# A change to a kernel

A Trainium2 kernel in Tile for eight cores. Each change is traced through the code before it is run; then its result is given, and at the end why.

## The inputs

From the reference program:

~~~python
D_MODEL = 1024
BATCH = 1
SEQ = 1024
DEPTH = 1
PLE_DIM = 256
N_DIFF_HEADS = 8
DIFF_HEAD_DIM = 64
DIFF_V_DIM = 2 * DIFF_HEAD_DIM
N_RET_HEADS = 4
RET_KEY_DIM = 128
RET_VAL_DIM = 2 * RET_KEY_DIM
D_FF = 4 * D_MODEL
Q_BLOCK = 128
RET_CHUNK = 128
EPS = 1e-6
DIFF_QK_W = N_DIFF_HEADS * 2 * DIFF_HEAD_DIM
DIFF_V_W = N_DIFF_HEADS * DIFF_V_DIM
RET_QK_W = N_RET_HEADS * RET_KEY_DIM
RET_V_W = N_RET_HEADS * RET_VAL_DIM
IN_SPLITS = (DIFF_QK_W, DIFF_QK_W, DIFF_V_W,
             RET_QK_W, RET_QK_W, RET_V_W, RET_V_W,
             D_MODEL, D_MODEL)
D_IN = sum(IN_SPLITS)
kernel_name = "hybrid_diffattn_retention_gated_block"
_drawn_inputs = setup_float32
def setup_float32(seed: int = 0) -> dict:
    key = jax.random.key(0)
    ks = jax.random.split(key, 24)
    f32 = jnp.float32
    nrm = lambda k, shape, s: (jax.random.normal(k, shape, f32) * s)
    gain = lambda k, shape: 1.0 + 0.02 * jax.random.normal(k, shape, f32)
    L = DEPTH
    return {
        "x": nrm(ks[0], (BATCH, SEQ, D_MODEL), 1.0),
        "p": nrm(ks[1], (DEPTH, BATCH, SEQ, PLE_DIM), 1.0),
        "g_mix": gain(ks[2], (L, D_MODEL)),
        "w_in": nrm(ks[3], (L, D_MODEL, D_IN), D_MODEL ** -0.5),
        "lam_q1": nrm(ks[4], (L, DIFF_HEAD_DIM), 0.1),
        "lam_k1": nrm(ks[5], (L, DIFF_HEAD_DIM), 0.1),
        "lam_q2": nrm(ks[6], (L, DIFF_HEAD_DIM), 0.1),
        "lam_k2": nrm(ks[7], (L, DIFF_HEAD_DIM), 0.1),
        "g_diff_sub": gain(ks[8], (L, DIFF_V_DIM)),
        "g_ret_sub": gain(ks[9], (L, N_RET_HEADS, RET_VAL_DIM)),
        "w_branch_diff": nrm(ks[10], (L, DIFF_V_W, D_MODEL), DIFF_V_W ** -0.5),
        "w_branch_ret": nrm(ks[11], (L, RET_V_W, D_MODEL), RET_V_W ** -0.5),
        "w_out": nrm(ks[12], (L, D_MODEL, D_MODEL), D_MODEL ** -0.5),
        "g_mlp": gain(ks[13], (L, D_MODEL)),
        "w_ff1": nrm(ks[14], (L, D_MODEL, D_FF), D_MODEL ** -0.5),
        "w_ff2": nrm(ks[15], (L, D_FF, D_MODEL), D_FF ** -0.5),
        "g_ple": gain(ks[16], (L, D_MODEL)),
        "w_ple_gate": nrm(ks[17], (L, D_MODEL, D_MODEL), D_MODEL ** -0.5),
        "w_ple": nrm(ks[18], (L, PLE_DIM, D_MODEL), PLE_DIM ** -0.5),
        "g_final": gain(ks[19], (D_MODEL,)),
    }
def setup_float32(seed=0):
    import zlib
    import numpy as np
    out = dict(_drawn_inputs(seed))
    spreads = {}
    factors = {'g_mix': 2.93,
     'lam_k1': 4.391,
     'lam_q2': 4.605,
     'g_diff_sub': 178.721,
     'g_ret_sub': 75.953,
     'g_mlp': 10.022,
     'g_ple': 200.0,
     'g_final': 22.994,
     'p': 8.0,
     'w_ple_gate': 8.0,
     'w_ple': 8.0}
    for name, (base, spread) in spreads.items():
        noise = np.random.default_rng([zlib.crc32(name.encode()), seed]).standard_normal(out[name].shape)
        drawn = base * np.exp(spread * noise) if base else spread * noise
        out[name] = __import__('jax').numpy.asarray(drawn.astype(out[name].dtype))
    for name, factor in factors.items():
        out[name] = (out[name] * factor).astype(out[name].dtype)
    return out
def setup_inputs():
    return {k: jnp.asarray(v).astype(jnp.bfloat16) for k, v in setup_float32(0).items()}
~~~

## The kernel

This version passes the check below.

~~~python
import numpy as np
from contextlib import ExitStack
import concourse.bass as bass
import concourse.tile as tile
from concourse import mybir
from concourse.libnrt import PhysicalAddress, get_dma_mask_from_physical, logical_to_physical_core_id
F32 = mybir.dt.float32
F16 = mybir.dt.float16
BF16 = mybir.dt.bfloat16
ACT = mybir.ActivationFunctionType
ALU = mybir.AluOpType
GROUPS = [list(range(8))]
EPS = 1e-6
P = 128
NT = 8
def input_shard_spec():
    return {}
def _tables():
    f = np.float64
    ident = np.eye(P, dtype=np.float16)
    q = np.arange(P)[:, None].astype(f)
    u = np.arange(1024)[None, :].astype(f)
    bias = np.zeros((8, P, 1024), np.float16)
    for h in range(8):
        slope = 2.0 ** (-(h + 1))
        dist = q + 896 - u
        bias[h] = np.where(dist >= 0, -slope * dist, -60000.0).astype(np.float16)
    m = np.arange(P).astype(f)
    dm = np.zeros((8, P, P), np.float16)
    cst = np.zeros((8, P, 2), np.float32)
    qd = np.zeros((8, P, P), np.float32)
    for c in range(8):
        g = np.log(1.0 - 2.0 ** (-5.0 - (c // 2)))
        dm[c] = np.where(m[None, :] >= m[:, None], np.exp(-g * (m[:, None] + 1)), 0.0)
        cst[c, :, 0] = np.exp(g * (P - 1 - m))
        cst[c, :, 1] = np.exp(g * P)
        qd[c] = 128 ** -0.5 if c % 2 else np.exp(g * (m + 1))[None, :]
    return ident, bias, dm, cst, qd
def kernel(tc, ins, outs):
    nc = tc.nc
    out = outs[0]
    ident_np, bias_np, dm_np, cst_np, qd_np = _tables()
    ident_d = nc.inline_tensor(ident_np, name="ident_tab")
    bias_d = nc.inline_tensor(bias_np, name="bias_tab")
    dm_d = nc.inline_tensor(dm_np, name="dm_tab")
    cst_d = nc.inline_tensor(cst_np, name="cst_tab")
    qd_d = nc.inline_tensor(qd_np, name="qd_tab")
    pid = nc.sync.partition_id()
    w_in = ins["w_in"]
    with ExitStack() as st:
        const = st.enter_context(tc.sbuf_pool(name="const", bufs=1))
        ring = st.enter_context(tc.sbuf_pool(name="ring", bufs=13))
        small = st.enter_context(tc.sbuf_pool(name="small", bufs=4))
        attn_stack = ExitStack()
        attn = attn_stack.enter_context(tc.sbuf_pool(name="attn", bufs=1))
        ps_stack = ExitStack()
        sps = ps_stack.enter_context(tc.psum_pool(name="sps", bufs=2))
        mm = ps_stack.enter_context(tc.psum_pool(name="mm", bufs=2))
        at = ps_stack.enter_context(tc.psum_pool(name="at", bufs=1))
        def slot(shape, dt=BF16):
            return ring.tile(shape, dt, name="w", tag="w")
        issued = []
        def weights(out, in_):
            if len(issued) > 2:
                nc.sync.value_load(issued[-3][0:1, 0, 0:2].bitcast(mybir.dt.int32))
            nc.sync.dma_start(out=out, in_=in_)
            issued.append(out)
        def load_cols(src):
            r = []
            for j in range(src.shape[1] // 512):
                t = slot([P, NT, 512])
                for k in (0, 4):
                    weights(out=t[:, k:k + 4, :], in_=src[k * P:(k + 4) * P, j * 512:(j + 1) * 512]
                                      .rearrange("(k p) c -> p k c", p=P))
                r.append(t)
            return r
        def w_sec(dst, off):
            nc.sync.dma_start(
                out=dst, in_=w_in[0, :, bass.ds(off, P)].rearrange("(k p) c -> p k c", p=P)
            )
        head = pid // 2
        ident = const.tile([P, P], F16, name="ident")
        xs = [slot([P, 4, 1024]) for _ in range(2)]
        def load_x(t):
            nc.sync.dma_start(out=xs[t // 4][:, t % 4, :], in_=ins["x"][0, t * P:(t + 1) * P, :])
        load_x(0)
        load_x(1)
        nc.sync.dma_start(out=ident[:], in_=ident_d[:, :])
        load_x(2)
        load_x(3)
        gmix = const.tile([8, P], BF16, name="gmix")
        nc.sync.dma_start(out=gmix[:], in_=ins["g_mix"][0, :].rearrange("(k p) -> k p", p=P))
        wq = slot([P, NT, 384])
        w_sec(wq[:, :, 0:128], pid * 128)
        w_sec(wq[:, :, 128:256], pid * 128 + 1024)
        for t in range(4, 8):
            load_x(t)
        w_sec(wq[:, :, 256:384], pid * 128 + 2048)
        biasT = attn.tile([P, 1024], F16, name="biasT")
        nc.sync.dma_start(out=biasT[:], in_=bias_d[bass.ds(pid, 1), :, :].rearrange("o p f -> p (o f)"))
        lamt = const.tile([P, 4, 64], BF16, name="lamt")
        for j, n in enumerate(("lam_q1", "lam_k1", "lam_q2", "lam_k2")):
            nc.sync.dma_start(out=lamt[:, j, :], in_=ins[n][0, :].partition_broadcast(P))
        wr = slot([P, NT, 128])
        w_sec(wr[:], head * 128 + (pid - head * 2) * 512 + 3072)
        qd = attn.tile([P, P], F32, name="qd")
        nc.sync.dma_start(out=qd[:], in_=qd_d[bass.ds(pid, 1), :, :].rearrange("o p f -> p (o f)"))
        wv = slot([P, NT, 256])
        w_sec(wv[:, :, 0:128], pid * 128 + 4096)
        w_sec(wv[:, :, 128:256], pid * 128 + 5120)
        dmT = attn.tile([P, P], F16, name="dmT")
        nc.sync.dma_start(out=dmT[:], in_=dm_d[bass.ds(pid, 1), :, :].rearrange("o p f -> p (o f)"))
        cst = const.tile([P, 2], F32, name="cst")
        nc.sync.dma_start(out=cst[:], in_=cst_d[bass.ds(pid, 1), :, :].rearrange("o p f -> p (o f)"))
        kdec, cdec = cst[:, 0:1], cst[:, 1:2]
        grow = const.tile([24, P], BF16, name="grow")
        for j, n in enumerate(("g_mlp", "g_ple", "g_final")):
            src = ins[n][:] if n == "g_final" else ins[n][0, :]
            nc.sync.dma_start(out=grow[j * 8:(j + 1) * 8, :], in_=src.rearrange("(k p) -> k p", p=P))
        gcol = const.tile([P, 2], BF16, name="gcol")
        nc.sync.dma_start(
            out=gcol[:, 1:2],
            in_=ins["g_ret_sub"].rearrange("l h v -> (l h v)")[bass.ds(pid * 128, 128)].rearrange("(p o) -> p o", o=1),
        )
        nc.sync.dma_start(out=gcol[:, 0:1], in_=ins["g_diff_sub"][0, :].rearrange("(p o) -> p o", o=1))
        hT = ring.tile([P, 2, NT, 512], F16, name="hT", tag="hT", bufs=1)
        misc = slot([P, 2, 1024])
        xown, pown = misc[:, 0, :], misc[:, 1, 0:256]
        nc.sync.dma_start(out=xown, in_=ins["x"][0, bass.ds(pid * 128, 128), :])
        nc.sync.dma_start(out=pown, in_=ins["p"][0, 0, bass.ds(pid * 128, 128), :])
        wga = load_cols(w_in[0, :, 6144:7168])
        wgr = load_cols(w_in[0, :, 7168:8192])
        wpl = const.tile([P, 2, 1024], BF16, name="wpl")
        nc.sync.dma_start(out=wpl[:], in_=ins["w_ple"][0, :, :].rearrange("(k p) c -> p k c", p=P))
        wbd = load_cols(ins["w_branch_diff"][0, :, :])
        wbr = load_cols(ins["w_branch_ret"][0, :, :])
        wo = load_cols(ins["w_out"][0, :, :])
        wf1 = load_cols(ins["w_ff1"][0, :, :])
        wf2 = {}
        for b, fh in ((0, 0), (1, 0), (0, 1), (1, 1), (2, 0), (2, 1), (3, 0), (3, 1)):
            t = wf2[b, fh] = slot([P, 16, 256])
            for k in (0, 8):
                r0 = fh * 2048 + k * P
                weights(out=t[:, k:k + 8, :], in_=ins["w_ff2"][0, r0:r0 + 1024, b * 256:(b + 1) * 256]
                                  .rearrange("(k p) c -> p k c", p=P))
        wpg = load_cols(ins["w_ple_gate"][0, :, :])
        nc.scalar.preload_act_table_set("natural_log_exp_and_others")
        G_MLP, G_PLE, G_RET, X3 = 1.0 / 16, 1.0 / 256, 1.0 / 4096, 1.0 / 16
        eps = const.tile([P, 4], F32, name="eps")
        for j, v in enumerate((EPS, EPS * G_MLP ** 2, EPS * G_PLE ** 2, EPS * G_RET ** 2)):
            nc.vector.memset(eps[:, j:j + 1], v)
        mhalf = const.tile([P, 1], F32, name="mhalf")
        nc.vector.memset(mhalf[:], -0.5)
        ones = const.tile([P, P], BF16, name="ones")
        nc.vector.memset(ones[:], 1.0)
        identb = const.tile([P, P], BF16, name="identb")
        nc.vector.tensor_copy(identb[:], ident[:])
        warm = attn.tile([P, 512], BF16, name="warm", tag="gr", bufs=1)
        nc.vector.memset(warm[:], 0.0)
        wps = mm.tile([P, 512], F32, name="wps", tag="mm")
        for _ in range(16):
            nc.tensor.matmul(wps[:], warm[:, 0:128], warm[:], start=True, stop=True)
        gc32 = const.tile([P, 2], F32, name="gc32")
        lprod = const.tile([P, 2, 64], F32, name="lprod")
        lsum = const.tile([P, 2], F32, name="lsum")
        lexp = const.tile([P, 2], F32, name="lexp")
        neglam = const.tile([P, 1], F32, name="neglam")
        gT = const.tile([P, 4, NT], F32, name="gT")
        def rsqrt(r):
            nc.gpsimd.tensor_tensor(r, r, mhalf[:], ALU.pow)
        def rstd_wide(r, ss, n, j=0):
            nc.scalar.activation(r, ss, ACT.Ln, scale=(1.0, G_MLP ** 2, (G_PLE / X3) ** 2, G_RET ** 2)[j] / n, bias=eps[:, j:j + 1])
            return nc.scalar.activation(r, r, ACT.Exp, scale=-0.5)
        qz = attn.tile([P, 2, 1024], F16, name="qz")
        nc.gpsimd.memset(qz[64:128, 0, :], 0.0)
        nc.gpsimd.memset(qz[0:64, 1, :], 0.0)
        kT = attn.tile([P, 1024], F16, name="kT")
        vv = attn.tile([P, NT, P], F16, name="vv")
        qkr = attn.tile([P, 2, 1024], F16, name="qkr")
        qrT, krT = qkr[:, 0, :], qkr[:, 1, :]
        vr = attn.tile([P, NT, P], F16, name="vr")
        def mean_sq(xt, on_dve):
            sq = attn.tile([P, 1024], BF16, name="sq", tag="pe", bufs=4)
            ss = small.tile([P, 1], F32, name="ss")
            if on_dve:
                nc.vector.tensor_tensor_reduce(out=sq[:], in0=xt, in1=xt, scale=1.0 / 1024, scalar=0.0,
                                               op0=ALU.mult, op1=ALU.add, accum_out=ss[:])
            else:
                nc.scalar.activation(sq[:], xt, ACT.Square, scale=1.0 / 32, accum_out=ss[:])
            r = small.tile([P, 1], F32, name="r")
            nc.gpsimd.tensor_scalar(r[:], ss[:], EPS, None, ALU.add)
            rsqrt(r[:])
            return r
        def h_pairs():
            h2 = [attn.tile([P, 2, 1024], F16, name="h", tag="lg", bufs=3) for _ in range(2)]
            return [h2[t // 2][:, t % 2, :] for t in range(4)]
        def scaled(h, c, t, r):
            nc.vector.tensor_scalar(h, xs[c][:, t, :], r[:], None, ALU.mult)
        def gains(src, j0, n):
            pg = at.tile([P, 32], BF16, name="pg", tag="pa")
            nc.tensor.transpose(pg[:, 0:n * 8], src[:], identb[0:n * 8, 0:n * 8])
            nc.vector.tensor_copy(gT[:, j0:j0 + n, :], pg[:, 0:n * 8].rearrange("p (j k) -> p j k", k=NT))
        def turned(c, hs):
            for k2 in range(4):
                pool, tag = ((mm, "mm"), (at, ("pa", "po")[k2 // 2]))[k2 % 2]
                pt = pool.tile([P, 2, 512], F16, name="pt", tag=tag)
                for k in range(2):
                    for t in range(4):
                        nc.tensor.transpose(pt[:, k, t * P:(t + 1) * P],
                                            hs[t][:, (k2 * 2 + k) * P:(k2 * 2 + k + 1) * P], ident[:])
                for k in range(2):
                    kk = k2 * 2 + k
                    if k2 % 2 == 0 or kk == 7:
                        nc.vector.tensor_scalar(hT[:, c, kk, :], pt[:, k, :], gT[:, 0, kk:kk + 1], None, ALU.mult)
                    else:
                        nc.scalar.activation(hT[:, c, kk, :], pt[:, k, :], ACT.Copy, scale=gT[:, 0, kk:kk + 1])
        def projT(w, j, c):
            ps = mm.tile([P, 512], F32, name="ps", tag="mm")
            for k in range(NT):
                nc.tensor.matmul(ps[:], w[:, k, j * P:(j + 1) * P], hT[:, c, k, :],
                                 start=(k == 0), stop=(k == NT - 1))
            return ps
        def proj_q(c):
            cs = slice(c * 512, (c + 1) * 512)
            ps = projT(wq, 0, c)
            nc.scalar.activation(qz[0:64, 0, cs], ps[0:64, :], ACT.Copy, scale=0.125)
            nc.vector.tensor_scalar(qz[64:128, 1, cs], ps[64:128, :], 0.125, None, ALU.mult)
        def proj_k(c):
            ps = projT(wq, 1, c)
            nc.scalar.copy(kT[:, c * 512:(c + 1) * 512], ps[:])
        def proj_v(c):
            ps = mm.tile([P, 4, P], F32, name="ps", tag="mm")
            for t in range(4):
                for k in range(NT):
                    nc.tensor.matmul(ps[:, t, :], hT[:, c, k, t * P:(t + 1) * P], wq[:, k, 256:384],
                                     start=(k == 0), stop=(k == NT - 1))
            nc.vector.tensor_copy(vv[:, c * 4:c * 4 + 4, :], ps[:])
        yaT = attn.tile([P, NT, P], F16, name="yaT")
        def att_scores(i):
            n = (i + 1) * P
            l2 = small.tile([P, 2], F32, name="l2")
            pexp = []
            for c in range(2):
                lg = attn.tile([P, 1024], F32, name="lg", tag="lg", bufs=3)
                last = 3.0e38
                for n0 in range(0, n, 512):
                    n1 = min(n, n0 + 512)
                    sc = sps.tile([P, 512], F32, name="sc", tag="sc")
                    nc.tensor.matmul(sc[:, :n1 - n0], qz[:, c, i * P:(i + 1) * P], kT[:, n0:n1], start=True, stop=True)
                    mx = small.tile([P, 1], F32, name="mx", bufs=6)
                    nc.vector.tensor_tensor_reduce(
                        out=lg[:, n0:n1], in0=sc[:, :n1 - n0], in1=biasT[:, 1024 - n + n0:1024 - n + n1], scale=-1.0,
                        scalar=last, op0=ALU.add, op1=ALU.min, accum_out=mx[:])
                    last = mx[:]
                pe = attn.tile([P, 1024], F16, name="pe", tag="pe", bufs=4)
                nc.scalar.activation(pe[:, :n], lg[:, :n], ACT.Exp, scale=-1.0, bias=mx[:], accum_out=l2[:, c:c + 1])
                pexp.append(pe)
            return pexp, l2
        def att_out(i, pexp, l2):
            n = (i + 1) * P
            rec = small.tile([P, 2], F32, name="rec")
            nc.vector.reciprocal(rec[:], l2[:])
            p0, p1 = pexp
            dg = attn.tile([P, 2, P], F16, name="dg", tag="dg", bufs=2)
            nc.vector.tensor_scalar(dg[:, 0, :], ident[:], rec[:, 0:1], None, ALU.mult)
            nc.vector.tensor_scalar(dg[:, 1, :], ident[:], rec[:, 1:2], neglam[:], ALU.mult, ALU.mult)
            aT = attn.tile([P, NT, P], F16, name="aT", tag="aT", bufs=2)
            for k0 in range(0, i + 1, 4):
                k1 = min(k0 + 4, i + 1)
                pool, tag = ((at, "pa"), (mm, "rt"))[k0 // 4]
                pa = pool.tile([P, 4, P], F32, name="pa", tag=tag)
                for k in range(k0, k1):
                    for c, pe in enumerate((p0, p1)):
                        nc.tensor.matmul(pa[:, k - k0, :], pe[:, k * P:(k + 1) * P], dg[:, c, :], start=(c == 0), stop=(c == 1))
                nc.scalar.copy(aT[:, k0:k1, :], pa[:, 0:k1 - k0, :])
            po = at.tile([P, 2, P], F32, name="po", tag="po")
            for k in range(i + 1):
                nc.tensor.matmul(po[:, 0, :], vv[:, k, :], aT[:, k, :], start=(k == 0), stop=(k == i))
            sq2 = attn.tile([P, P], BF16, name="sq2", tag="sq2", bufs=2)
            nc.scalar.activation(sq2[:], po[:, 0, :], ACT.Square)
            nc.tensor.matmul(po[:, 1, :], ones[:], sq2[:], start=True, stop=True)
            rb = attn.tile([P, P], F32, name="rb", tag="rb", bufs=2)
            rstd_wide(rb[:], po[:, 1, :], 128)
            nc.vector.scalar_tensor_tensor(yaT[:, i, :], po[:, 0, :], gc32[:, 0:1], rb[:], ALU.mult, ALU.mult)
        pend = []
        def attention(i):
            if i < NT:
                pend.append((i, *att_scores(i)))
            if i == NT or len(pend) > 1:
                att_out(*pend.pop(0))
        msg = attn.tile([P, NT, 128], F32, name="msg")
        yrT, ssr = msg[:, :, 0:64].bitcast(F16), msg[:, :, 64:128].bitcast(BF16)
        R = attn.tile([P, NT, P], F32, name="R")
        def sigmoid(ps):
            e = attn.tile([P, 512], F32, name="e", tag="e", bufs=2)
            nc.scalar.activation(e[:], ps, ACT.Exp, scale=-1.0)
            nc.vector.tensor_scalar(e[:], e[:], 1.0e30, 1.0, ALU.min, ALU.add)
            nc.scalar.activation(e[:], e[:], ACT.Ln)
            return e
        def proj_ret(c):
            cs = slice(c * 512, (c + 1) * 512)
            ps = mm.tile([P, 4, P], F32, name="ps", tag="mm")
            for t in range(4):
                for k in range(NT):
                    nc.tensor.matmul(ps[:, t, :], hT[:, c, k, t * P:(t + 1) * P], wv[:, k, 0:128],
                                     start=(k == 0), stop=(k == NT - 1))
            nc.scalar.copy(vr[:, c * 4:c * 4 + 4, :], ps[:])
            ps = projT(wv, 1, c)
            gr = attn.tile([P, 512], F16, name="gr", tag="gr", bufs=1)
            nc.vector.tensor_scalar(gr[:], ps[:], gc32[:, 1:2], None, ALU.mult)
            e = sigmoid(ps[:])
            nc.scalar.activation(e[:], e[:], ACT.Exp, scale=-1.0)
            nc.vector.tensor_tensor(sil[:, cs], gr[:], e[:], ALU.mult)
        def proj_qk():
            mine = attn.tile([P, 1024], F16, name="mine", tag="mine", bufs=1)
            peer = attn.tile([P, 1024], F16, name="peer", tag="peer", bufs=1)
            for c in range(2):
                ps = projT(wr, 0, c)
                nc.vector.tensor_tensor(mine[:, c * 512:(c + 1) * 512].rearrange("p (j r) -> p j r", j=4),
                                        ps[:].rearrange("p (j r) -> p j r", j=4),
                                        qd[:].unsqueeze(1).broadcast_to([P, 4, P]), ALU.mult)
            with tc.collective(replica_groups=GROUPS, shared_outs=[peer[:]], sems=1, stream="pair") as cc:
                for arm in tc.SwitchCoreId([mybir.EngineType.Pool], n=256):
                    rank = arm.logical % 8
                    me, to = (logical_to_physical_core_id(arm.logical - rank + q, arm.node_id_4, trn_type="TRN2")
                              for q in (rank, rank ^ 1))
                    addr = PhysicalAddress.from_phys(to, node_id=arm.node_id_4)
                    cc.remote_dma(peer[:], mine[:], remote_sem=cc.sems[0], pid=addr.pnc, routing_id=addr.rid,
                                  dma_engine_mask=get_dma_mask_from_physical(me, to))
                    cc.wait_inc(cc.sems[0], bin(get_dma_mask_from_physical(to, me)).count("1"), acquire=[peer[:]])
            me = nc.gpsimd.partition_id()
            nc.gpsimd.tensor_copy(qkr[:, bass.ds(me % 2, 1), :], mine[:].unsqueeze(1))
            nc.gpsimd.tensor_copy(qkr[:, bass.ds(1 - me % 2, 1), :], peer[:].unsqueeze(1))
        def retention(c):
            ps = mm.tile([P, 4, P], F32, name="ps", tag="rt")
            pk = mm.tile([P, 4, P], F16, name="pk", tag="rt")
            for j in range(4):
                cs = slice((c * 4 + j) * P, (c * 4 + j + 1) * P)
                nc.tensor.matmul(ps[:, j, :], krT[:, cs], qrT[:, cs], start=True, stop=True)
            for j in range(4):
                cs = slice((c * 4 + j) * P, (c * 4 + j + 1) * P)
                nc.tensor.transpose(pk[:, j, :], krT[:, cs], ident[:])
            s16 = attn.tile([P, 4, P], F16, name="s16", tag="s16", bufs=2)
            nc.vector.tensor_tensor(s16[:], ps[:], dmT[:].unsqueeze(1).broadcast_to([P, 4, P]), ALU.mult)
            kd = attn.tile([P, 4, P], F16, name="kd", tag="kd", bufs=2)
            nc.scalar.activation(kd[:], pk[:], ACT.Copy, scale=kdec)
            pr = mm.tile([P, 4, P], F32, name="pr", tag="rt")
            for j in range(4):
                nc.tensor.matmul(pr[:, j, :], kd[:, j, :], vr[:, c * 4 + j, :], start=True, stop=True)
            for j in range(4):
                i = c * 4 + j
                if i == NT - 1:
                    break
                if i == 0:
                    nc.vector.tensor_copy(R[:, 1, :], pr[:, 0, :])
                else:
                    nc.vector.scalar_tensor_tensor(R[:, i + 1, :], R[:, i, :], cdec, pr[:, j, :], ALU.mult, ALU.add)
            rs = slice(c * 4 + 1, min(c * 4 + 5, NT))
            nc.vector.tensor_copy(R16[:, rs, :], R[:, rs, :])
            po = mm.tile([P, 4, P], F32, name="po", tag="rt")
            for j in range(4):
                i = c * 4 + j
                cs = slice(i * P, (i + 1) * P)
                nc.tensor.matmul(po[:, j, :], vr[:, i, :], s16[:, j, :], start=True, stop=(i == 0))
                if i > 0:
                    nc.tensor.matmul(po[:, j, :], R16[:, i, :], qrT[:, cs], start=False, stop=True)
            c4 = slice(c * 4, c * 4 + 4)
            sq4 = attn.tile([P, 4, P], BF16, name="sq4", tag="sq4", bufs=1)
            nc.scalar.activation(sq4[:], po[:], ACT.Square)
            nc.vector.tensor_tensor(yrT[:, c4, :], po[:], sil[:, c * 512:(c + 1) * 512].rearrange("p (j r) -> p j r", j=4), ALU.mult)
            p2 = mm.tile([P, 4, P], F32, name="p2", tag="rt")
            nc.tensor.matmul(p2[:], ones[:], sq4[:], start=True, stop=True)
            nc.scalar.copy(ssr[:, c4, :], p2[:])
        def a2a(*pairs):
            with tc.collective(replica_groups=GROUPS, shared_outs=[d[:] for d, _ in pairs], sems=len(pairs)) as cc:
                for sem, (dst, src) in zip(cc.sems, pairs):
                    inc = cc.remote_dma_broadcast_einops(dst[:], src[:], remote_sem=sem, rearrange="R p S f -> S p R f")
                    cc.wait_inc(sem, inc, acquire=[dst[:]])
        xT = const.tile([P, NT, P], BF16, name="xT")
        hown = attn.tile([P, NT, P], F16, name="hown")
        pT = const.tile([P, 2, P], F16, name="pT")
        xg = const.tile([P, NT, P], F16, name="xg")
        def own_rows():
            pt = mm.tile([P, NT, P], BF16, name="ptx", tag="rt")
            for k in range(NT):
                nc.tensor.transpose(pt[:, k, :], xown[:, k * P:(k + 1) * P], identb[:])
            nc.vector.tensor_copy(xT[:], pt[:])
            me = nc.gpsimd.partition_id()
            nc.gpsimd.tensor_copy(hown[:].unsqueeze(1), hT[:, bass.ds(me // 4, 1), :, bass.ds((me % 4) * P, P)])
            p16 = attn.tile([P, 256], F16, name="p16")
            nc.vector.tensor_copy(p16[:], pown)
            ppt = mm.tile([P, 2, P], F16, name="ppt", tag="rt")
            for k in range(2):
                nc.tensor.transpose(ppt[:, k, :], p16[:, k * P:(k + 1) * P], ident[:])
            nc.vector.tensor_copy(pT[:], ppt[:])
            nc.gpsimd.tensor_tensor(xg[:], xT[:], gT[:, 1, :].unsqueeze(2).broadcast_to([P, NT, P]), ALU.mult)
        def ple_rows():
            for hf in range(2):
                ps = bank()
                for k in range(2):
                    nc.tensor.matmul(ps[:], pT[:, k, :], wpl[:, k, hf * 512:(hf + 1) * 512], start=(k == 0), stop=(k == 1))
                nc.scalar.activation(hp[:, hf * 512:(hf + 1) * 512], ps[:], ACT.Copy, scale=0.5 * X3)
        with tc.manual_schedule(engines={mybir.EngineType.DVE, mybir.EngineType.Activation, mybir.EngineType.Pool}):
            h0, h1 = h_pairs(), h_pairs()
            rs = [mean_sq(xs[0][:, t, :], t == 1) for t in range(4)]
            scaled(h0[0], 0, 0, rs[0])
            scaled(h0[1], 0, 1, rs[1])
            gains(gmix, 0, 1)
            scaled(h0[2], 0, 2, rs[2])
            scaled(h0[3], 0, 3, rs[3])
            turned(0, h0)
            rs = [mean_sq(xs[1][:, 0, :], False), mean_sq(xs[1][:, 1, :], True)]
            proj_q(0)
            rs.append(mean_sq(xs[1][:, 2, :], False))
            scaled(h1[0], 1, 0, rs[0])
            scaled(h1[1], 1, 1, rs[1])
            proj_k(0)
            rs.append(mean_sq(xs[1][:, 3, :], False))
            scaled(h1[2], 1, 2, rs[2])
            proj_v(0)
            scaled(h1[3], 1, 3, rs[3])
            turned(1, h1)
        gains(grow, 1, 3)
        nc.vector.tensor_scalar(gT[:, 1, :], gT[:, 1, :], G_MLP, None, ALU.mult)
        nc.vector.tensor_scalar(gT[:, 2, :], gT[:, 2, :], G_PLE / X3, None, ALU.mult)
        nc.vector.tensor_scalar(gc32[:, 0:1], gcol[:, 0:1], 0.8, None, ALU.mult)
        nc.vector.tensor_scalar(gc32[:, 1:2], gcol[:, 1:2], G_RET, None, ALU.mult)
        for j in range(2):
            nc.vector.tensor_tensor(lprod[:, j, :], lamt[:, 2 * j, :], lamt[:, 2 * j + 1, :], ALU.mult)
        nc.vector.reduce_sum(lsum[:], lprod[:], axis=mybir.AxisListType.X)
        nc.scalar.activation(lexp[:], lsum[:], ACT.Exp)
        nc.vector.scalar_tensor_tensor(neglam[:], lexp[:, 1:2], -0.2, lexp[:, 0:1], ALU.add, ALU.subtract)
        attention(0)
        attention(1)
        proj_q(1)
        proj_k(1)
        proj_v(1)
        attention(2)
        attention(3)
        proj_qk()
        R16 = attn.tile([P, NT, P], F16, name="R16", tag="mine", bufs=1)
        sil = attn.tile([P, 1024], F16, name="sil", tag="peer", bufs=1)
        own_rows()
        attention(4)
        attention(5)
        proj_ret(0)
        attention(6)
        retention(0)
        attention(7)
        proj_ret(1)
        attention(8)
        retention(1)
        rmsg = ring.tile([P, NT, 128], F32, name="rmsg", tag="hT", bufs=1)
        yaA = const.tile([P, NT, P], F16, name="yaA")
        yrR, ssA = rmsg[:, :, 0:64].bitcast(F16), rmsg[:, :, 64:128].bitcast(BF16)
        a2a((yaA, yaT), (rmsg, msg))
        sg = const.tile([P, 2, NT, P], F16, name="sg")
        for a, w in ((0, wga), (1, wgr)):
            for hf in range(2):
                ps = mm.tile([P, 4, P], F32, name="ps", tag="mm")
                for j in range(4):
                    for k in range(NT):
                        nc.tensor.matmul(ps[:, j, :], w[hf][:, k, j * P:(j + 1) * P], hown[:, k, :],
                                         start=(k == 0), stop=(k == NT - 1))
                e = sigmoid(ps[:].rearrange("p j r -> p (j r)"))
                nc.scalar.activation(sg[:, a, hf * 4:hf * 4 + 4, :], e[:].rearrange("p (j r) -> p j r", j=4), ACT.Exp, scale=-1.0)
        ps_stack.close()
        attn_stack.close()
        late = st.enter_context(tc.sbuf_pool(name="late", bufs=1, reuse_waits="tile"))
        rp = st.enter_context(tc.psum_pool(name="rp", bufs=8, reuse_waits="tile"))
        def bank():
            return rp.tile([P, 512], F32, name="b", tag="b")
        def stage(w, rhs, evict, ks=6):
            pss = [bank() for _ in range(4)]
            for lo, hi in ((0, ks), (ks, NT)):
                for n in range(4):
                    for k in range(lo, hi):
                        nc.tensor.matmul(pss[n][:, 0:P], w[0][:, k, n * P:(n + 1) * P], rhs[:, k, :],
                                         start=(k == 0), stop=(k == NT - 1))
                    if hi == NT:
                        evict(n, pss[n][:, 0:P])
            for n in range(4, 8):
                ps = bank()
                for k in range(NT):
                    nc.tensor.matmul(ps[:, 0:P], w[1][:, k, (n - 4) * P:(n - 3) * P], rhs[:, k, :],
                                     start=(k == 0), stop=(k == NT - 1))
                evict(n, ps[:, 0:P])
        gB = late.tile([P, 1024], BF16, name="gB")
        nc.sync.dma_start(out=gB[:], in_=ins["g_final"][:].partition_broadcast(P))
        order = ExitStack()
        order.enter_context(tc.manual_schedule(engines={mybir.EngineType.PE, mybir.EngineType.Activation, mybir.EngineType.DVE}))
        mr = late.tile([P, NT, P], F32, name="mr")
        m16 = late.tile([P, NT, P], F16, name="m16")
        hp = late.tile([P, 1024], F16, name="hp")
        later = []
        def flush(keep=0):
            while len(later) > keep:
                later.pop(0)()
        ssH = late.tile([P, 4, P], F32, name="ssH")
        def ev_diff(n, ps):
            nc.vector.tensor_tensor(mr[:, n, :], ps, sg[:, 0, n, :], ALU.mult)
            if n == 3:
                for h in (0, 2):
                    nc.vector.tensor_tensor(ssH[:, h:h + 2, :], ssA[:, 2 * h:2 * h + 4:2, :], ssA[:, 2 * h + 1:2 * h + 4:2, :], ALU.add)
                    rstd_wide(ssH[:, h:h + 2, :], ssH[:, h:h + 2, :], 256, 3)
            if n in (4, 6):
                h = n - 4
                yh = yrR[:, 2 * h:2 * h + 4, :].rearrange("p (h o) r -> p h o r", o=2)
                nc.vector.tensor_tensor(yh, yh, ssH[:, h:h + 2, :].unsqueeze(2).broadcast_to([P, 2, 2, P]), ALU.mult)
        def ev_ret(n, ps):
            t = late.tile([P, P], F32, name="t", tag="t", bufs=3)
            nc.vector.tensor_tensor(t[:], ps, sg[:, 1, n, :], ALU.mult)
            flush()
            later.append(lambda: nc.vector.tensor_tensor(m16[:, n, :], t[:], mr[:, n, :], ALU.add))
        stage(wbd, yaA, ev_diff)
        ple_rows()
        stage(wbr, yrR, ev_ret, 4)
        flush()
        x1T = late.tile([P, NT, P], F32, name="x1T")
        x1g = late.tile([P, NT, P], F16, name="x1g")
        ss1 = bank()
        def ev_out(n, ps):
            nc.vector.scalar_tensor_tensor(x1g[:, n, :], ps, gT[:, 1, n:n + 1], xg[:, n, :], ALU.mult, ALU.add)
            nc.vector.tensor_tensor(x1T[:, n, :], ps, xT[:, n, :], ALU.add)
            sq = late.tile([P, P], BF16, name="sqb", tag="sqb", bufs=8)
            nc.scalar.activation(sq[:], x1T[:, n, :], ACT.Square)
            if n >= 4:
                flush(2)
            later.append(lambda: nc.tensor.matmul(ss1[:, 0:P], ones[:], sq[:], start=(n == 0), stop=(n == NT - 1)))
        stage(wo, m16, ev_out)
        fT = late.tile([P, 32, P], F16, name="fT")
        r1 = late.tile([P, P], F32, name="r1")
        def ev_ff1(f0, ps, nf):
            u = late.tile([P, nf, P], F32, name="u", tag=f"u{nf}", bufs=2)
            nc.vector.tensor_tensor(u[:], ps, r1[:].unsqueeze(1).broadcast_to([P, nf, P]), ALU.mult)
            nc.vector.scalar_tensor_tensor(fT[:, f0:f0 + nf, :], u[:], 0.0, u[:], ALU.max, ALU.mult)
        pss = [bank() for _ in range(4)]
        for lo, hi in ((0, 6), (6, NT)):
            for j in range(4):
                for k in range(lo, hi):
                    nc.tensor.matmul(pss[j][:, 0:P], wf1[0][:, k, j * P:(j + 1) * P], x1g[:, k, :],
                                     start=(k == 0), stop=(k == NT - 1))
                if lo and j == 0:
                    flush()
        rstd_wide(r1[:], ss1[:, 0:P], 1024, 1)
        nc.scalar.activation(small.tile([P, 1], F32, name="tl")[:], r1[:, 0:1], ACT.Tanh)
        nc.gpsimd.tensor_scalar(x1T[:], x1T[:], X3, None, ALU.mult)
        for j in range(4):
            ev_ff1(j, pss[j][:, 0:P].unsqueeze(1), 1)
        for b in range(1, 8):
            ps = bank()
            for j in range(4):
                for k in range(NT):
                    nc.tensor.matmul(ps[:, j * P:(j + 1) * P], wf1[b][:, k, j * P:(j + 1) * P], x1g[:, k, :],
                                     start=(k == 0), stop=(k == NT - 1))
            ev_ff1(b * 4, ps[:].rearrange("p (j r) -> p j r", j=4), 4)
        x2T = late.tile([P, NT, P], F16, name="x2T")
        x2g = late.tile([P, NT, P], F16, name="x2g")
        ss2 = bank()
        x2r = rp.tile([P, NT, P], F16, name="x2r", tag="b")
        def ev_ff2(n, ps):
            nc.vector.scalar_tensor_tensor(x2T[:, n, :], ps, X3, x1T[:, n, :], ALU.mult, ALU.add)
            nc.vector.tensor_scalar(x2g[:, n, :], x2T[:, n, :], gT[:, 2, n:n + 1], None, ALU.mult)
            sq = late.tile([P, P], BF16, name="sqb", tag="sqb", bufs=8)
            nc.scalar.activation(sq[:], x2T[:, n, :], ACT.Square)
            def sums():
                nc.tensor.matmul(ss2[:, 0:1], sq[:], ones[:, 0:1], start=(n == 0), stop=(n == NT - 1))
                nc.tensor.transpose(x2r[:, n, :], x2T[:, n, :], ident[:])
            if n >= 4:
                flush(1)
            later.append(sums)
        def ff2_half(ps, n, fh):
            w = wf2[n // 2, fh]
            for f in range(16):
                nc.tensor.matmul(ps[:, 0:P], w[:, f, (n % 2) * P:(n % 2 + 1) * P], fT[:, fh * 16 + f, :],
                                 start=(fh == 0 and f == 0), stop=(fh == 1 and f == 15))
        pss = [bank() for _ in range(4)]
        for fh in range(2):
            for n in range(4):
                ff2_half(pss[n], n, fh)
                if fh:
                    ev_ff2(n, pss[n][:, 0:P])
        for n in range(4, 8):
            ps = bank()
            ff2_half(ps, n, 0)
            ff2_half(ps, n, 1)
            ev_ff2(n, ps[:, 0:P])
        xh = late.tile([P, 1024], F16, name="xh")
        x3 = late.tile([P, 1024], F16, name="x3")
        x3g = late.tile([P, 1024], F16, name="x3g")
        r2 = late.tile([P, 1], F32, name="r2")
        ssc = late.tile([P, 4], F32, name="ssc")
        pre = late.tile([P, 1], F32, name="pre")
        def gate(ps, g, ks):
            for k in ks:
                nc.tensor.matmul(ps[:, 0:256], x2g[:, k, :], wpg[g // 2][:, k, (g % 2) * 256:(g % 2 + 1) * 256],
                                 start=(k == 0), stop=(k == NT - 1))
        pps = [bank() for _ in range(5)]
        gate(pps[0], 0, range(7))
        flush()
        nc.vector.tensor_scalar(r2[:], ss2[:, 0:1], 4 * (G_PLE / X3) ** 2 / 1024, 4 * EPS * G_PLE ** 2, ALU.mult, ALU.add)
        rsqrt(r2[:])
        gate(pps[0], 0, range(7, 8))
        x2f = x2r[:].rearrange("p j r -> p (j r)")
        for hf in range(2):
            c5 = slice(hf * 512, (hf + 1) * 512)
            nc.vector.tensor_tensor(xh[:, c5], x2f[:, c5], hp[:, c5], ALU.add)
        for g in (1, 2):
            gate(pps[g], g, range(NT))
        for h in range(2):
            for k in range(NT):
                nc.tensor.matmul(pps[3 + h][:, 0:P], x2g[:, k, :], wpg[1][:, k, 256 + h * P:384 + h * P],
                                 start=(k == 0), stop=(k == NT - 1))
        CUT = (0, 256, 512, 768, 896, 1024)
        cols = [slice(a, b) for a, b in zip(CUT, CUT[1:])]
        ths = {}
        def tanh(g):
            ths[g] = late.tile([P, 256], F16, name="th", tag="th", bufs=3)[:, 0:CUT[g + 1] - CUT[g]]
            nc.scalar.activation(ths[g], pps[g][:, 0:CUT[g + 1] - CUT[g]], ACT.Tanh, scale=r2[:])
        def square(g):
            nc.scalar.activation(late.tile([P, 256], BF16, name="sqc", tag="sqc", bufs=2)[:], x3[:, cols[g]],
                                 ACT.Square, scale=1.0 / 32, accum_out=ssc[:, g:g + 1])
        def gated(g):
            nc.vector.tensor_tensor(ths[g], ths[g], hp[:, cols[g]], ALU.mult)
        def summed(g):
            nc.vector.tensor_tensor(x3[:, cols[g]], ths[g], xh[:, cols[g]], ALU.add)
        def gained(g, eng):
            eng.tensor_tensor(x3g[:, cols[g]], x3[:, cols[g]], gB[:, cols[g]], ALU.mult)
        tanh(0)
        tanh(1)
        gated(0)
        summed(0)
        square(0)
        gained(0, nc.gpsimd)
        gated(1)
        tanh(2)
        summed(1)
        square(1)
        gained(1, nc.gpsimd)
        tanh(3)
        gated(2)
        nc.vector.scalar_tensor_tensor(pre[:], ssc[:, 0:1], EPS * X3 * X3, ssc[:, 1:2], ALU.add, ALU.add)
        summed(2)
        tanh(4)
        square(2)
        gained(2, nc.gpsimd)
        gated(3)
        summed(3)
        gated(4)
        summed(4)
        nc.vector.tensor_tensor(pre[:], pre[:], ssc[:, 2:3], ALU.add)
        cols[3:] = [slice(768, 1024)]
        r3 = ssc[:, 3:4]
        nc.vector.tensor_tensor_reduce(out=late.tile([P, 256], BF16, name="sqd")[:], in0=x3[:, cols[3]], in1=x3[:, cols[3]],
                                       scale=1.0 / 1024, scalar=pre[:], op0=ALU.mult, op1=ALU.add, accum_out=r3)
        rsqrt(r3)
        gained(3, nc.vector)
        W = 1024 // 4
        yo = late.tile([P, 1024], BF16, name="yo")
        for c0 in range(0, 1024, W):
            if c0 < 640:
                nc.vector.tensor_scalar(yo[:, c0:c0 + W], x3g[:, c0:c0 + W], r3, None, ALU.mult)
            else:
                nc.scalar.activation(yo[:, c0:c0 + W], x3g[:, c0:c0 + W], ACT.Copy, scale=r3)
        order.close()
        near = slot([P, 4, 3, W])
        far = ring.tile([P, 4, 4, W], BF16, name="far", tag="hT", bufs=1)
        NEAR = [(near[:, c], slice(0, P), c * W, W) for c in range(4)]
        FAR = [(far[:, c], slice(0, P), c * W, W) for c in range(4)]
        with tc.collective(replica_groups=GROUPS, shared_outs=[near[:], far[:]], sems=8) as cc:
            for arm in tc.SwitchCoreId([mybir.EngineType.Pool], n=256):
                rank = arm.logical % 8
                phys = [logical_to_physical_core_id(arm.logical - rank + q, arm.node_id_4, trn_type="TRN2") for q in range(8)]
                to = PhysicalAddress.from_phys(phys[0], node_id=arm.node_id_4)
                masks = [get_dma_mask_from_physical(q, phys[0]) for q in phys]
                if rank == 0:
                    cc.wait_entry_barrier(synchronizes=[near[:], far[:]])
                    for pieces, sems, ranks in ((NEAR, cc.sems[:4], (1, 2, 3)), (FAR, cc.sems[4:], (4, 5, 6, 7))):
                        for (dst, rows, _, _), sem in zip(pieces, sems):
                            cc.wait_inc(sem, sum(bin(masks[q]).count("1") for q in ranks), acquire=[dst[rows]])
                else:
                    pieces, sems, first = (NEAR, cc.sems[:4], 1) if rank < 4 else (FAR, cc.sems[4:], 4)
                    for (dst, rows, c0, n), sem in zip(pieces, sems):
                        cc.remote_dma(dst[rows, rank - first, :], yo[rows, c0:c0 + n], remote_sem=sem, pid=to.pnc,
                                      routing_id=to.rid, dma_engine_mask=masks[rank])
        with tc.If(pid == 0):
            nc.sync.dma_start(out=out[0, 0:P, :], in_=yo[:])
            turns = [(*piece, *who) for pair in zip(NEAR, FAR) for piece, who in zip(pair, ((1, 3), (4, 4)))]
            for src, rows, c0, n, first, ranks in turns:
                dst = out[0, first * P:(first + ranks) * P, c0:c0 + n].rearrange("(r p) f -> p r f", p=P)
                nc.sync.dma_start(out=dst[rows], in_=src[rows])
~~~

## The check

Each version is built for the chip and then run in the instruction-level simulator with its race detector on. The run must end, and the outputs must be finite and agree with the reference within bounds. A version can fail by a data race, a semaphore race, a deadlock, NaN or inf, wrong values, a read of memory that it has not written, or a refusal by the build. The simulator fills memory that was never written with NaN and refuses most reads of bytes that still belong to an earlier tile. Tile gives a tile its slot at its first write; tiles of one tag take their slots in the order in which the code first writes them, while other ready work may be reordered; a deadlock over slots is found when the kernel is built. The race detector takes semaphore waits and drains, with what follows from them, as order. Queue order serves between TensorE's matmuls and transposes, except in the row-tile case below; on another engine it does not order a compute instruction's write after an earlier compute instruction's read, whatever the distance. It also counts as data races, when nothing orders them, two engines on one PSUM bank and 32-partition quadrant, reads included; two matmuls from different row tiles of one tiling mode into one bank and quadrant; and two Pool instructions in which different Q7 cores both read or both write the same 16 partitions, the cores being counted from each operand's start partition. A wait on an engine's compute instruction covers its earlier compute instructions. Most reads of SBUF or PSUM bytes last written under another tensor's name are refused, padding included.

## Change 1, to the kernel above

~~~diff
--- before.py
+++ after.py
@@ -291,12 +291,10 @@
         msg = attn.tile([P, NT, 128], F32, name="msg")
         yrT, ssr = msg[:, :, 0:64].bitcast(F16), msg[:, :, 64:128].bitcast(BF16)
         R = attn.tile([P, NT, P], F32, name="R")
-        def sigmoid(ps):
-            e = attn.tile([P, 512], F32, name="e", tag="e", bufs=2)
-            nc.scalar.activation(e[:], ps, ACT.Exp, scale=-1.0)
-            nc.vector.tensor_scalar(e[:], e[:], 1.0e30, 1.0, ALU.min, ALU.add)
-            nc.scalar.activation(e[:], e[:], ACT.Ln)
-            return e
+        def sigmoid(e, ps):
+            nc.scalar.activation(e, ps, ACT.Exp, scale=-1.0)
+            nc.vector.tensor_scalar(e, e, 1.0e30, 1.0, ALU.min, ALU.add)
+            nc.scalar.activation(e, e, ACT.Ln)
         def proj_ret(c):
             cs = slice(c * 512, (c + 1) * 512)
             ps = mm.tile([P, 4, P], F32, name="ps", tag="mm")
@@ -308,7 +306,8 @@
             ps = projT(wv, 1, c)
             gr = attn.tile([P, 512], F16, name="gr", tag="gr", bufs=1)
             nc.vector.tensor_scalar(gr[:], ps[:], gc32[:, 1:2], None, ALU.mult)
-            e = sigmoid(ps[:])
+            e = attn.tile([P, 512], F32, name="e", tag="e", bufs=2)
+            sigmoid(e[:], ps[:])
             nc.scalar.activation(e[:], e[:], ACT.Exp, scale=-1.0)
             nc.vector.tensor_tensor(sil[:, cs], gr[:], e[:], ALU.mult)
         def proj_qk():
@@ -455,6 +454,7 @@
         yrR, ssA = rmsg[:, :, 0:64].bitcast(F16), rmsg[:, :, 64:128].bitcast(BF16)
         a2a((yaA, yaT), (rmsg, msg))
         sg = const.tile([P, 2, NT, P], F16, name="sg")
+        gl = slot([P, 2, NT, P], F32)
         for a, w in ((0, wga), (1, wgr)):
             for hf in range(2):
                 ps = mm.tile([P, 4, P], F32, name="ps", tag="mm")
@@ -462,8 +462,7 @@
                     for k in range(NT):
                         nc.tensor.matmul(ps[:, j, :], w[hf][:, k, j * P:(j + 1) * P], hown[:, k, :],
                                          start=(k == 0), stop=(k == NT - 1))
-                e = sigmoid(ps[:].rearrange("p j r -> p (j r)"))
-                nc.scalar.activation(sg[:, a, hf * 4:hf * 4 + 4, :], e[:].rearrange("p (j r) -> p j r", j=4), ACT.Exp, scale=-1.0)
+                nc.vector.tensor_copy(gl[:, a, hf * 4:hf * 4 + 4, :], ps[:])
         ps_stack.close()
         attn_stack.close()
         late = st.enter_context(tc.sbuf_pool(name="late", bufs=1, reuse_waits="tile"))
@@ -497,8 +496,14 @@
             while len(later) > keep:
                 later.pop(0)()
         ssH = late.tile([P, 4, P], F32, name="ssH")
+        def gate_of(a, hf):
+            g = gl[:, a, hf * 4:hf * 4 + 4, :]
+            sigmoid(g, g)
+            nc.scalar.activation(sg[:, a, hf * 4:hf * 4 + 4, :], g, ACT.Exp, scale=-1.0)
         def ev_diff(n, ps):
             nc.vector.tensor_tensor(mr[:, n, :], ps, sg[:, 0, n, :], ALU.mult)
+            if n in (1, 2):
+                gate_of(1, n - 1)
             if n == 3:
                 for h in (0, 2):
                     nc.vector.tensor_tensor(ssH[:, h:h + 2, :], ssA[:, 2 * h:2 * h + 4:2, :], ssA[:, 2 * h + 1:2 * h + 4:2, :], ALU.add)
@@ -512,6 +517,8 @@
             nc.vector.tensor_tensor(t[:], ps, sg[:, 1, n, :], ALU.mult)
             flush()
             later.append(lambda: nc.vector.tensor_tensor(m16[:, n, :], t[:], mr[:, n, :], ALU.add))
+        gate_of(0, 0)
+        gate_of(0, 1)
         stage(wbd, yaA, ev_diff)
         ple_rows()
         stage(wbr, yrR, ev_ret, 4)
~~~

### Trace

1. The diff, hunk by hunk.
 - `sigmoid(ps)` becomes `sigmoid(e, ps)`. It no longer makes tile `e` and works in place on what it is given.
 - `proj_ret` makes `e` itself (pool `attn`, tag `e`, `bufs=2`, [P, 512] F32) and calls `sigmoid(e[:], ps[:])`.
 - After `a2a`, a new tile `gl = slot([P, 2, NT, P], F32)` is made in pool `ring`, tag `w`.
 - In the gate loop, the sigmoid and the write of `sg` give way to `nc.vector.tensor_copy(gl[:, a, hf * 4:hf * 4 + 4, :], ps[:])`, from a PSUM tile of tag `mm`.
 - `gate_of(a, hf)` is added. It runs the sigmoid in place on `gl` and writes `sg`.
 - `ev_diff` calls `gate_of(1, 0)` at n = 1 and `gate_of(1, 1)` at n = 2.
 - `gate_of(0, 0)` and `gate_of(0, 1)` are called before `stage(wbd, yaA, ev_diff)`.

2. `sigmoid` and `proj_ret`. Three instructions run as before on the same `e` of 512 F32: Exp from `ps`, the min and add on VectorE, then Ln. The Exp with scale -1.0 and the product with `gr` follow. Only the place of the `attn.tile` call moved, and the first write is still the Exp. The two trips, c = 0 and c = 1, take the two buffers of tag `e`. Values are unchanged.

3. Operands of the new copy. `ps` is [P, 4, P] F32, which is 2048 bytes and one PSUM bank. `gl[:, a, hf*4:hf*4+4, :]` is [P, 4, 128] F32. VectorE may read PSUM and write SBUF, so the operands are legal. The tile takes 2·8·128·4 = 8192 bytes per partition. The largest tile of tag `w` is [P, 8, 512] BF16, also 8192 bytes, so the slot does not grow.

4. Are the sigmoid values still right? For a = 0, hf = 0, the copy holds the raw logits. `gate_of(0, 0)` computes exp(-x), min with 1e30 plus 1, Ln, then exp of the negative into `sg[:, 0, 0:4, :]`. That is the arithmetic of the old loop on the same F32 values. `sg[:, 0]` is written before `stage(wbd, ...)`, and `sg[:, 1]` at n = 1 and n = 2, ahead of `ev_ret`. Each read of `sg` has its writer earlier in the code, under the same name.

5. Does `gl` get its slot? Tag `w` has `bufs=13`. Tiles of the tag are first written in code order, so the tiles are numbered by first write.
 - 0 and 1 are `xs`, 2 is `wq`, 3 is `wr`, 4 is `wv`, 5 is `misc`.
 - `load_cols` on a width of 1024 makes two tiles: `wga` 6-7, `wgr` 8-9, `wbd` 10-11, `wbr` 12-13, `wo` 14-15.
 - `wf1` has width 4096, so 4096 / 512 = 8 tiles: 16-23.
 - `wf2` has eight pairs in its loop: 24-31.
 - `wpg` is 32-33.
 - `gl` is first written by the copy in the gate loop, later in the code than every weight load, so it is 34.
 - `near` moves from 34 to 35.

6. What must be released before tile 34 gets a slot? With 13 slots, at most 12 of tiles 0-33 may still be held, so at least 22 must be released. By the order within the tag, `wpg` (32, 33) must also be written before `gl`. Tiles 24-33 have their readers in the feed-forward and PLE stages, after `stage(wbd, ...)`. The question is which of 0-23 can finish with no value of `gl`.

7. Releases that do not need `gl`.
 - `xs` is read by `mean_sq` and `scaled`, `wq` by `proj_q`, `proj_k` and `proj_v`, `wr` by `proj_qk`, `wv` by `proj_ret`, and `misc` by `own_rows`. All come before the gate loop: 6 tiles.
 - The gate loop's first trip (a = 0, hf = 0) writes `ps` in one of two `mm` buffers and reads `wga[0]`. The second trip uses the other buffer and reads `wga[1]`.
 - The third trip (a = 1, hf = 0) needs a buffer back, and a buffer comes back only when its `tensor_copy` into `gl` has run.
 - So `wga` can be released, making 8 tiles, while `wgr` cannot until `gl` has a slot.

8. Releases beyond that. `wbd` is read by `stage(wbd, yaA, ev_diff)`. The stage's banks are in pool `rp`, opened after `ps_stack.close()`. Granting, as an upper bound, that banks are free, four `pss` tiles plus further `bank()` tiles fill without eviction. The evictions multiply by `sg[:, 0, n, :]`, which `gate_of` derives from `gl`. `wbr` multiplies `yrR`, rescaled inside `ev_diff` at n = 4 and n = 6 on VectorE, in fixed order behind n = 0, which needs `sg`. `wo` multiplies `m16`, which comes from `mr` and `sg`. `wf1` multiplies `x1g`, which comes from `wo`'s output. So `wbr`, `wo`, `wf1` and everything after them all depend on `gl`.

9. Count. The generous set released without `gl` is tiles 0-7, `wgr` and `wbd`: 8 + 2 + 2 = 12. The strict count is 8. With 13 slots, 8 releases reach tile 20 and 12 releases reach tile 24. Tile 34 needs 22. The shortfall is 10 to 14 releases, so no reordering of ready work closes it.

10. The cycle in words. The copy into `gl` waits for a `w` slot behind `wpg[1]`. The slots for the later loads wait on reads of `wbr`, `wo` and `wf1`. Those reads wait on `sg`, and `sg` waits on `gl`. Could `gl` overtake the loads, since VectorE and the sync queue are separate? Tiles of one tag are first written in code order, so it cannot. In the earlier code, tile 34 was `near`, first written by the closing gather, which comes later in the code than every read of the weights. The same position was harmless there, because nothing earlier waited on it.

11. The remaining places.
 - `weights` issues a `value_load` of `issued[-3]`, which only adds reads to earlier tiles and loosens nothing.
 - `ssH` at n = 3 follows the two `gate_of` calls with the same Ln and Exp functions.
 - In-place Exp, minimum and Ln on `g` alternate between ScalarE and VectorE with dependencies tracked on `gl`. The Trainium skill's VectorE page warns that a read after a write on one engine needs a semaphore. These are tracked accesses, so the waits are generated.

12. Weighing. The operands, sizes, values and read order are sound. The slot order of tag `w` is not: `gl` stands behind ten tiles (24-33), plus most of `wf1`, whose slots can be freed only through `gl`. This holds on every schedule and is met while slots are being assigned, so the forecast is a deadlock over slots found when the kernel is built.

Verdict before the run: it deadlocks (chance of passing: 3 in 100).

### Result

The version deadlocked.

~~~text
concourse.bass_interp.DeadlockException: Deadlock detected!
Tile ps_1900 (needed by I-1901, InstMatmult from kernel.py::463) is waiting for a slot of tag 'mm' of pool 'mm' (bufs=2); all of that tag's slots are held by ps_1832, ps_1866.
Tile w_265 (needed by I-268, InstDMACopy from kernel.py::66) is waiting for a slot of tag 'w' (without tag= or offset=, a tile's tag is its name) of pool 'ring' (bufs=13); all of that tag's slots are held by w_172, w_179, w_188, w_195, w_202, w_209, w_216, w_223, w_230, w_237, w_244, w_251, w_258.
If the tiles on a line above must be live at the same time, raise bufs= for their tag or give some of them another tag.
Core 0, ins I-275, InstDMACopy from kernel.py::66 deadlocked waiting for instruction I-268, InstDMACopy from kernel.py::66 to start in instruction I-275
Core 0, ins I-277, InstTensorLoad from kernel.py::65 deadlocked waiting for instruction I-268, InstDMACopy from kernel.py::66 to complete in instruction I-277
Core 0, ins I-278, InstDMACopy from kernel.py::66 deadlocked waiting for instruction I-268, InstDMACopy from kernel.py::66 to start in instruction I-278
Core 0, ins I-281, InstTensorLoad from kernel.py::65 deadlocked waiting for instruction I-271, InstDMACopy from kernel.py::66 to complete in instruction I-281
Core 0, ins I-291, InstTensorLoad from kernel.py::65 deadlocked waiting for instruction I-282, InstDMACopy from kernels/ti
~~~

## Trying a fix

Step 10 found this fault. `ps_1900` is step 7's third trip, with `ps_1832` and `ps_1866` waiting on `gl`. `w_265`, behind thirteen held slots `w_172` to `w_258`, fits step 9's strict count of 8. The logits need storage outside tag `w`; `sg` already has it.

~~~diff
--- before.py
+++ after.py
@@ -455,5 +455,4 @@
         a2a((yaA, yaT), (rmsg, msg))
         sg = const.tile([P, 2, NT, P], F16, name="sg")
-        gl = slot([P, 2, NT, P], F32)
         for a, w in ((0, wga), (1, wgr)):
             for hf in range(2):
@@ -463,5 +462,5 @@
                         nc.tensor.matmul(ps[:, j, :], w[hf][:, k, j * P:(j + 1) * P], hown[:, k, :],
                                          start=(k == 0), stop=(k == NT - 1))
-                nc.vector.tensor_copy(gl[:, a, hf * 4:hf * 4 + 4, :], ps[:])
+                nc.vector.tensor_copy(sg[:, a, hf * 4:hf * 4 + 4, :], ps[:])
         ps_stack.close()
         attn_stack.close()
@@ -498,7 +497,8 @@
         ssH = late.tile([P, 4, P], F32, name="ssH")
         def gate_of(a, hf):
-            g = gl[:, a, hf * 4:hf * 4 + 4, :]
-            sigmoid(g, g)
-            nc.scalar.activation(sg[:, a, hf * 4:hf * 4 + 4, :], g, ACT.Exp, scale=-1.0)
+            g = sg[:, a, hf * 4:hf * 4 + 4, :]
+            e = late.tile([P, 4, P], F32, name="eg", tag="eg", bufs=2)
+            sigmoid(e[:], g)
+            nc.scalar.activation(g, e[:], ACT.Exp, scale=-1.0)
         def ev_diff(n, ps):
             nc.vector.tensor_tensor(mr[:, n, :], ps, sg[:, 0, n, :], ALU.mult)
~~~

The copies now write `sg`, already in pool `const`, so the third trip gets its bank and `near` is tile 34 again. Two F32 scratch buffers add 4096 bytes to `late`, about 55 KB against about 71 KB freed by `attn`. Overwriting `sg` follows its first read through the minimum and Ln. The new risk is F16 rounding of the logits, about one part in 2048, comparable to the rounding of `sg` itself. It should stay within bounds. Chance of passing: 88 in 100.

The patched version passed the check.

The run passed, so the cycle over slots is gone and the outputs stay within bounds. It does not time the deferral, and the patched version was not run on a chip. The patch cures the fault and keeps change 1's order of the gate arithmetic: `gate_of(0, 0)` and `gate_of(0, 1)` before `stage(wbd, ...)`, and the two calls for `a = 1` inside it. It gives up F32 storage of the raw logits, which `sg` now holds in F16. The code shows no second place to mend.

## Why change 1 failed

The rule, from the description of Tile under "The check", is that tiles of one tag are first written in code order. A tile added at the end of a tag therefore needs slots for all earlier tiles first. Before the change, the gate loop drained `ps` through `e` of `attn` into `sg` of `const`, so that drain waited on no slot of tag `w`.

On a chip. The build stops while the instructions are being ordered, so no program exists and nothing reaches a chip.

The trace in hindsight. The forecast was right. Steps 5 to 9 decided it: `gl` is tile 34, 22 releases are needed, and the strict count of 8 fits the message. The 12 of step 9 was a generous bound; with 8 the shortfall is 14. Step 7 gave the `mm` half of the cycle.

Step 12 is loose: "plus most of `wf1`". `gl` stands behind all eight `wf1` tiles; by the strict count, five hold slots at the stop and three (21 to 23) lack them.

Step 5 swaps two numbers: `xs[1]` is first written by `load_x(4)`, after the first `w_sec` into `wq`, so by first write `wq` is 1 and `xs[1]` is 2. No count changes.

The patched version's pass bears out step 12 that nothing but the slot order was at fault.

To carry over. When a change adds a tile to a shared slot tag, number the tag's tiles by first write and check that every earlier tile, and then the new tile itself, can get its slot without anything that waits for the new tile.
